# A change to a kernel

A Trainium2 kernel in Tile. Each change is traced through the code before it is run; then its result is given, and at the end why.

## The inputs

From the reference program:

~~~python
D_MODEL = 1024
BATCH = 1
SEQ = 1024
DEPTH = 1
D_MIX = D_MODEL
HEAD_DIM = 64
N_Q_HEADS = (D_MIX // 2) // HEAD_DIM
N_KV_HEADS = 2
Q_PER_KV = N_Q_HEADS // N_KV_HEADS
D_ATTN = N_Q_HEADS * HEAD_DIM
D_KV = N_KV_HEADS * HEAD_DIM
WINDOW = 128
ATTN_BLOCK = 128
ROPE_THETA = 10000.0
D_S5 = D_MIX // 4
S5_GROUP = 16
S5_GROUPS = D_S5 // S5_GROUP
S5_STATE = 64
D_LRU = D_MIX - D_ATTN - D_S5
LRU_HEADS = 4
LRU_HEAD_DIM = D_LRU // LRU_HEADS
LRU_CONV = 4
LRU_C = 8.0
D_IN = D_ATTN + 2 * D_KV + D_S5 + 2 * D_LRU
SPLITS = (D_ATTN, D_ATTN + D_KV, D_ATTN + 2 * D_KV, D_ATTN + 2 * D_KV + D_S5, D_ATTN + 2 * D_KV + D_S5 + D_LRU)
D_FF = ((8 * D_MODEL // 3 + 127) // 128) * 128
FFN_CONV = 3
ALPHA = (2 * DEPTH) ** 0.25
BETA = (8 * DEPTH) ** -0.25
LN_EPS = 1e-5
RMS_EPS = 1e-6
kernel_name = 'hymba_swa_s5_rglru_deepnorm_trunk'
_first_inputs = setup_inputs
_narrow_inputs = setup_inputs
~~~

The reference program's inputs, by name, type and shape:

~~~text
x: float32 [1, 1024, 1024]
w_in: float32 [1, 1024, 1536]
b_in: float32 [1, 1536]
attn_sinks: float32 [1, 8]
s5_a_re: float32 [1, 16, 64]
s5_a_im: float32 [1, 16, 64]
s5_b_re: float32 [1, 16, 64, 16]
s5_b_im: float32 [1, 16, 64, 16]
s5_c_re: float32 [1, 16, 16, 64]
s5_c_im: float32 [1, 16, 16, 64]
s5_d: float32 [1, 256]
s5_log_dt: float32 [1, 16]
s5_glu_w: float32 [1, 256, 256]
s5_glu_b: float32 [1, 256]
lru_conv_w: float32 [1, 4, 256]
lru_conv_b: float32 [1, 256]
lru_wx: float32 [1, 4, 64, 64]
lru_bx: float32 [1, 256]
lru_wa: float32 [1, 4, 64, 64]
lru_ba: float32 [1, 256]
lru_a_param: float32 [1, 256]
mix_norm_g: float32 [1, 1024]
w_out: float32 [1, 1024, 1024]
b_out: float32 [1, 1024]
ln1_g: float32 [1, 1024]
ln1_b: float32 [1, 1024]
ffn_w_gate: float32 [1, 1024, 2816]
ffn_w_up: float32 [1, 1024, 2816]
ffn_conv_w: float32 [1, 3, 2816]
ffn_conv_b: float32 [1, 2816]
ffn_w_down: float32 [1, 2816, 1024]
ln2_g: float32 [1, 1024]
ln2_b: float32 [1, 1024]
~~~

## The kernel

This version passes the check below. Parts that the changes do not touch are left out, as marked.

~~~python
import itertools
import math
from contextlib import contextmanager
from contextlib import ExitStack
import concourse.bass as bass
import concourse.tile as tile
from concourse import mybir
from concourse._compat import with_exitstack
F32 = mybir.dt.float32
F32R = mybir.dt.float32r
I32 = mybir.dt.int32
AF = mybir.ActivationFunctionType
ALU = mybir.AluOpType
MULT, ADD, SUB, MAX, MIN = ALU.mult, ALU.add, ALU.subtract, ALU.max, ALU.min
AHEAD = 1
LAG = (0, 2, 3, 7)
NPRE = 17
ROUND = (0, 4, 1, 2, 5, 3)
NA, MS_BY = 0, "pppp"
WARM = 3
FIRST = ((0, 1), (0, 2), (1, 1), (1, 2), (2, 1), (2, 2), (0, 3))
CUT, SUMS_BY, PARTS_BY = 2, "pvpppvvp", "vvvppvvv"
ORDER = ('xr0', 'xr0', 'xr1', 'gg0', 'xr1', 'gg0', 'k0', 'gg1', 'k0', 'gg1', 'q0', 'q1', 'q0', 'q1', 'v0', 'q3', 'q2', 'q2', 'q3', 'v0')
AGENDA = {
    "ap": (91, 99, 101, 101, 101, 102, 102, 102, 102, 102, 103, 113),
    "q3": (24, 28, 28),
    "ms": (16, 19, 32, 40),
    "raw": (44, 142, 209),
    "q1": (13, 14, 14),
    "q0": (12, 12, 14),
    "zl": (22, 24, 24, 26, 30, 32, 34, 34),
    "w": (21, 40, 41, 48, 83, 83),
    "s5": (2, 2, 4, 4, 6, 6, 6, 9, 9, 11, 12, 12, 13, 29),
    "lru0": (3, 7, 10, 12, 12, 12, 12, 13, 15, 34),
    "xb": (103, 103, 104, 105, 105, 106, 107, 111),
    "v": (20, 26),
    "lru1": (9, 12, 12, 14, 17, 18, 20, 30, 34, 44),
    "q2": (17, 22, 26),
    "k": (10, 10, 11),
    "zi": (24, 30, 30, 34, 38, 40, 42, 42),
    "xp": (111, 111, 111, 112, 115, 116, 117, 118, 118, 119),
}
L = 1024
D = 1024
NK = D // 128
NB = L // 128
NFF = 22
NG = 16
CH = 16
NS = 64
NP = NG // 2
T5 = 8
NC5 = L // T5
ALPHA = 2.0 ** 0.25
LN_EPS = 1e-5
RMS_EPS = 1e-6
MAGIC = 12582912.0
LN2_HI = 0.693359375
LN2_LO = -2.12194440e-4
PI2_1 = 6.28125
PI2_2 = 0.0019340515136718750
PI2_3 = 1.2556659146e-06
ROWS = [("b_in", 12), ("s5_glu_b", 2), ("lru_conv_w", 8), ("lru_conv_b", 2), ("lru_bx", 2), ("lru_ba", 2),
        ("lru_a_param", 2), ("mix_norm_g", 8), ("ln1_g", 8), ("ln1_b", 8), ("ffn_conv_w", 66), ("ffn_conv_b", 22)]
ROW0 = {}
# ... lines 66 to 69 left out
NROWS = _r
class Trunk:
    def __init__(self, ctx, tc, I):
        self.tc, self.nc, self.I = tc, tc.nc, I
        self.wq, self.wraw, self.wpair = [], {}, {}
        self.sq = {}
        self.n_load = self.n_split = self.n_got = 0
        P = lambda name, bufs, **kw: ctx.enter_context(tc.tile_pool(name=name, bufs=bufs, **kw))
        self.cst = P("cst", 1)
        self.sm = P("sm", 1)
        self.s4 = P("s4", 47)
        self.yp = P("yp", 3)
        self.ps_ = P("ps", 8, space=bass.MemoryType.PSUM)
        self.dr = P("dr", 1, space=bass.MemoryType.DRAM)
    def big(self, shape, name, dt=F32):
        return self.s4.tile(shape, dt, tag="s4", name=name)
    def ps(self, shape, name):
        return self.ps_.tile(shape, F32, tag="ps", name=name)
    def small(self, shape, name, dt=F32):
        n = 4
        for s in shape[1:]:
            n *= s
        for lim, bufs in ((64, 64), (512, 12)):
            if n <= lim:
                return self.sm.tile(shape, dt, tag=f"sm{lim}", name=name, bufs=bufs)
        return self.big(shape, name, dt)
    def T(self, out, in_):
        k = in_.shape[0]
        self.nc.tensor.transpose(out, in_, self.ident[:k, :k])
    def col(self, name, i=0):
        j = ROW0[name] + i
        return self.cols[:, j:j + 1]
    def split(self, hi, lo, src, scale=None, e=None):
        nc = self.nc
        e = e or nc.vector
        if scale is None:
            self.hi = nc.scalar.activation(hi, src, AF.Copy)
            e.tensor_tensor(out=lo, in0=src, in1=hi.bitcast(F32), op=SUB)
        else:
            nc.scalar.activation(hi, src, AF.Copy, scale=scale)
            nc.vector.scalar_tensor_tensor(out=lo, in0=src, scalar=scale, in1=hi.bitcast(F32), op0=MULT, op1=SUB)
    @contextmanager
    def after(self, ins):
        if ins is None:
            yield
            return
        bb = self.nc.cur_bb.bb.instructions
        last = bb[-1]
        yield
        bb = self.nc.cur_bb.bb.instructions
        k = next(i for i in reversed(range(len(bb))) if bb[i] is last) + 1
        dep = mybir.DependencyInfo(mybir.DependencyClass.NoSync, mybir.DependencyReason.DATA)
        for i in bb[k:]:
            self.tc.add_manual_dep(i, ins.name, dep, reason="after")
    def mm3(self, out, a, b, first, last, more=False):
        nc = self.nc
        (ah, al), (bh, bl) = a, b
        self.mm = nc.tensor.matmul(out, ah, bh, start=first, stop=False, skip_group_check=more)
        nc.tensor.matmul(out, ah, bl, start=False, stop=False, skip_group_check=more)
        nc.tensor.matmul(out, al, bh, start=False, stop=last, skip_group_check=more)
    def wplan(self, *units):
        self.wq.extend(units)
    def w_cols(self, name, f):
        return self.I[name][f], None
    def w_rows(self, name, kt, scale=None):
        return self.I[name][0, kt * 128:(kt + 1) * 128, :], scale
    def wload(self, n):
        while self.n_load < min(n, len(self.wq)):
            src, _ = self.wq[self.n_load]
            raw = self.big(list(src.shape), "wraw")
            self.nc.sync.dma_start(out=raw, in_=src)
            self.wraw[self.n_load] = raw
            self.n_load += 1
    def wsplit(self, n):
        while self.n_split < min(n, len(self.wq)):
            i = self.n_split
            self.wload(i + 1)
            raw = self.wraw.pop(i)
            sh = list(raw.shape)
            hi, lo = self.big(sh, "whi", F32R), self.big(sh, "wlo", F32R)
            sc = self.wq[i][1]
            self.split(hi, lo, raw, sc and self.col(*sc))
            self.wpair[i] = (hi, lo)
            self.n_split += 1
    def wget(self, ahead=2):
        i = self.n_got
        self.n_got += 1
        self.wsplit(i + 1 + ahead)
        self.wload(self.n_split + 2)
        return self.wpair.pop(i)
    def consts(self):
        nc, I = self.nc, self.I
        c = self.cst.tile([128, 392 + NROWS], F32, name="pack")
        nc.sync.dma_start(out=c, in_=I["pack"])
        self.ident, self.mask = c[:, 0:128], c[:, 128:384]
        self.sinks, self.cols = c[:, 384:392], c[:, 392:392 + NROWS]
        self.ones = self.cst.tile([128, 2], F32, name="ones")
        nc.gpsimd.memset(self.ones, 1.0)
        self.mhalf = self.cst.tile([128, 8], F32, name="mhalf")
        nc.gpsimd.memset(self.mhalf, -0.5)
    def acc_exp(self, out, x, nm):
        nc = self.nc
        v = nc.vector
        sh = list(x.shape)
        t = lambda s, dt=F32: self.small(sh, f"{nm}_{s}", dt)
        xc, n, r, p, e = t("x"), t("n"), t("r"), t("p"), t("e", I32)
        v.tensor_scalar(xc, x, -87.0, 88.0, MAX, MIN)
        v.tensor_scalar(n, xc, 1.4426950408889634, MAGIC, MULT, ADD)
        v.tensor_scalar(n, n, MAGIC, None, SUB)
        v.scalar_tensor_tensor(r, n, -LN2_HI, xc, MULT, ADD)
        v.scalar_tensor_tensor(r, n, -LN2_LO, r, MULT, ADD)
        v.tensor_scalar(p, r, 1.0 / 5040, None, MULT)
        for k in (720, 120, 24, 6, 2, 1):
            v.scalar_tensor_tensor(p, p, 1.0 / k, r, ADD, MULT)
        v.tensor_scalar(e, n, 127.0, 8388608.0, ADD, MULT)
        v.scalar_tensor_tensor(out, p, 1.0, e.bitcast(F32), ADD, MULT)
    def cmul(self, orr, oi, a, b, shape, nm, eng=None, eng2=None):
        e = eng or self.nc.vector
        e2 = eng2 or e
        (ar, ai), (br, bi) = a, b
# ... lines 190 to 195 left out
        e.tensor_tensor(out=t1, in0=ai, in1=bi, op=MULT)
        e.tensor_tensor(out=orr, in0=orr, in1=t1, op=SUB)
        e2.tensor_tensor(out=oi, in0=ar, in1=bi, op=MULT)
        e2.tensor_tensor(out=t2, in0=ai, in1=br, op=MULT)
        e2.tensor_tensor(out=oi, in0=oi, in1=t2, op=ADD)
    def s5_loads(self):
        nc, I = self.nc, self.I
        self.s5p = self.big([128, 536], "s5pack")
        nc.sync.dma_start(out=self.s5p, in_=I["s5_pack"])
        self.s5dd = self.big([2 * CH, NP, CH], "s5dd")
        nc.sync.dma_start(out=self.s5dd, in_=I["s5_dd"])
    def s5(self, ud):
        nc, I = self.nc, self.I
        v, po, S = nc.vector, nc.gpsimd, self.small
        prm = self.s5p[:, 0:24]
        br, bi, Cr, Ci = (self.s5p[:, 24 + i * 128:152 + i * 128].rearrange("p (r c) -> p r c", c=CH) for i in range(4))
# ... lines 212 to 214 left out
        lam_re = S([128, NP], "s5lr")
        v.tensor_scalar(lam_re, a_re, -1e-4, None, MIN)
        ang, n, r = S([128, NP], "s5ang"), S([128, NP], "s5n"), S([128, NP], "s5r")
        v.tensor_tensor(out=ang, in0=dt, in1=lam_im, op=MULT)
        v.tensor_scalar(n, ang, 1.0 / (2 * math.pi), MAGIC, MULT, ADD)
        v.tensor_scalar(n, n, MAGIC, None, SUB)
        v.scalar_tensor_tensor(r, n, -PI2_1, ang, MULT, ADD)
        v.scalar_tensor_tensor(r, n, -PI2_2, r, MULT, ADD)
        v.scalar_tensor_tensor(r, n, -PI2_3, r, MULT, ADD)
        v.tensor_scalar(r, r, math.pi, -math.pi, MIN, MAX)
        x = S([128, NP], "s5x")
        v.tensor_tensor(out=x, in0=dt, in1=lam_re, op=MULT)
        yield
        snh, sn, cs, q = S([128, NP], "s5snh"), S([128, NP], "s5sn"), S([128, NP], "s5cs"), S([128, NP], "s5q")
        nc.scalar.activation(snh, r, AF.Sin, scale=0.5)
        nc.scalar.activation(sn, r, AF.Sin)
        decay = S([128, NP], "s5dec")
# ... lines 232 to 252 left out
        for m in (1, 2, 4):
            sh = [128, NP, m]
            self.cmul(Pr[:, :, m + 1:2 * m + 1], Pi[:, :, m + 1:2 * m + 1],
                      (Pr[:, :, 1:m + 1], Pi[:, :, 1:m + 1]),
                      (Pr[:, :, m:m + 1].to_broadcast(sh), Pi[:, :, m:m + 1].to_broadcast(sh)), sh, f"s5p{m}")
        v.tensor_scalar(nr, Pr[:, :, 1], 1.0, None, SUB)
        v.tensor_tensor(out=cr, in0=nr, in1=lam_re, op=MULT)
        v.tensor_tensor(out=t, in0=Pi[:, :, 1], in1=lam_im, op=MULT)
# ... lines 261 to 263 left out
        v.tensor_tensor(out=t, in0=nr, in1=lam_im, op=MULT)
        v.tensor_tensor(out=ci, in0=ci, in1=t, op=SUB)
        v.tensor_tensor(out=ci, in0=ci, in1=den, op=MULT)
        sh = [128, NP, CH]
        Br, Bi = S(sh, "s5Br"), S(sh, "s5Bi")
        self.cmul(Br, Bi, (br, bi), (cr.unsqueeze(2).to_broadcast(sh), ci.unsqueeze(2).to_broadcast(sh)), sh, "s5bb")
        yield
        sh = [128, NP, T5, CH]
        pw = lambda X, o: X[:, :, o:o + T5].unsqueeze(3).to_broadcast(sh)
        bc = lambda X: X.unsqueeze(2).to_broadcast(sh)
        CAr, CAi = self.big(sh, "s5CAr"), self.big(sh, "s5CAi")
# ... lines 275 to 295 left out
        WT = []
# ... lines 297 to 316 left out
        CA = []
# ... lines 318 to 361 left out
        U, H = self.s5U, []
# ... lines 363 to 392 left out
        dy = self.dr.tile([NG, CH, T5, NC5], F32, name="dy")
        yg = []
        for h in range(2):
            Y = self.big([128, 8, NC5], f"s5Y{h}")
# ... lines 397 to 440 left out
    def s5_bounce(self, h, ud):
        nc = self.nc
        nc.sync.dma_start(out=self.du[h * 8:h * 8 + 8].rearrange("g c j t -> (g c) (j t)"),
                          in_=ud.rearrange("p j t -> p (j t)"))
        Ut = self.big([128, 8, NC5], f"s5U{h}")
        for k in range(T5):
            nc.sync.dma_start(out=Ut[k * CH:(k + 1) * CH],
                              in_=self.du[h * 8:h * 8 + 8, :, T5 - 1 - k, :].rearrange("g c t -> c g t"))
        self.s5U.append(Ut)
# ... lines 450 to 454 left out
            pt = self.ps([128, 4, 128], "xp")
# ... lines 456 to 463 left out
    def quads(self, n):
        return tuple([self.big([128, 2, 512], f"{n}{s}", F32R) for _ in range(4)] for s in "hl")
    def proj_half(self, W, X, hf, nm):
        hi, lo = W
        p = self.ps([128, 512], nm)
        xh, xl = X[hf]
        for k in range(NK):
            j, i = divmod(k, 2)
            self.mm3(p, (hi[:, k, :], lo[:, k, :]), (xh[j][:, i, :], xl[j][:, i, :]), k == 0, k == NK - 1)
        return p
    def in_half(self, W, f, hf, t, func=AF.Identity):
        p = self.proj_half(W, self.X, hf, "pin")
        self.nc.scalar.activation(t[:, hf * 512:(hf + 1) * 512], p, func, bias=self.col("b_in", f))
    def lru_setup(self):
        nc, I = self.nc, self.I
        v, S = nc.vector, self.small
        lw = self.cst.tile([128, 2, 2, 128], F32, name="lw")
# ... lines 481 to 498 left out
        self.lc = self.cst.tile([128, 2], F32, name="lc")
        self.lnc = self.cst.tile([128, 2], F32, name="lnc")
        v.tensor_scalar(self.lc, sp, 4.0, None, MULT)
        v.tensor_scalar(self.lnc, sp, -4.0, None, MULT)
        self.lb = self.cst.tile([128, 4], F32, name="lb")
        self.lh = [self.cst.tile([128, 1], F32, name=f"lh{i}") for i in range(2)]
        j = ROW0["lru_bx"]
        v.tensor_scalar(self.lb, self.cols[:, j:j + 4], 0.5, None, MULT)
    def lru(self, xr, hf):
# ... lines 508 to 511 left out
        T = [{}, {}]
        xcs = []
        def conv(i):
            if i == 0:
                xcs.append(self.big([128, 2, 512], "lxc"))
            xc = xcs[0][:, i]
            cw = lambda k: self.col("lru_conv_w", 2 * k + i)
            v.tensor_scalar(xc, xr[i][:, s], cw(3), self.col("lru_conv_b", i), MULT, ADD)
            for k in (2, 1, 0):
                d = 3 - k
                a = 0 if hf else d
                v.scalar_tensor_tensor(xc[:, a:], xr[i][:, o + a - d:o + 512 - d], cw(k), xc[:, a:], MULT, ADD)
            T[i]["xc"] = xc
        def gates(i):
            xc = T[i]["xc"]
            g = self.big([128, 2, 512], "lg")
            for q, w, b in ((0, self.lw[1], self.lb[:, 2 + i:3 + i]), (1, self.lw[0], self.lb[:, i:i + 1])):
                p = self.ps([128, 512], "lp")
                nc.tensor.matmul(p, w[:, i, :], xc, start=True, stop=True)
                nc.scalar.activation(g[:, q], p, AF.Tanh, scale=0.5, bias=b)
            am = self.big([128, 2, 512], "lam")
            c, n = self.lc[:, i:i + 1], self.lnc[:, i:i + 1]
            nc.scalar.activation(am[:, 0], g[:, 0], AF.Exp, scale=n, bias=n)
            nc.scalar.activation(g[:, 0], g[:, 0], AF.Tanh, scale=c, bias=c)
            nc.scalar.activation(am[:, 1], am[:, 0], AF.Square)
            T[i].update(g=g, am=am)
        def mids(i):
            t = T[i]
            v.scalar_tensor_tensor(t["am"][:, 1], t["am"][:, 1], 1.0, t["g"][:, 0], ADD, MULT)
            v.scalar_tensor_tensor(t["g"][:, 1], t["g"][:, 1], 1.0, t["xc"], ADD, MULT)
# ... lines 542 to 552 left out
        for i in range(2):
            m = T[i]["am"][:, 1]
            nc.scalar.activation(m, m, AF.Sqrt)
            if hf == 0:
                nc.gpsimd.memset(m[:, 0:1], 1.0)
        yield
        for i in range(2):
# ... lines 560 to 572 left out
    def rope0(self, t):
        sw = self.big([128, L], "rsw")
        for q in range(4):
            o = (q ^ 1) * 32
            self.nc.sync.dma_start(out=sw[q * 32:q * 32 + 32, :], in_=t[o:o + 32, :])
        return sw
    def rope1(self, t, sw):
        nc = self.nc
        nc.vector.tensor_tensor(out=t, in0=t, in1=self.cos, op=MULT)
        nc.gpsimd.tensor_tensor(out=sw, in0=sw, in1=self.sin, op=MULT)
        nc.vector.tensor_tensor(out=t, in0=t, in1=sw, op=ADD)
    def halves(self, t, nm):
        hi, lo = self.big([128, L], nm + "h", F32R), self.big([128, L], nm + "l", F32R)
        self.split(hi, lo, t)
        return hi, lo
    def stack_k(self, hl):
        self.kd = []
        for g in range(2):
            ts = [self.big([128, L], f"kd{g}", F32R) for _ in range(2)]
            for t, x in zip(ts, hl):
                for q in range(2):
                    self.nc.sync.dma_start(out=t.bitcast(F32)[q * 64:q * 64 + 64, :],
                                           in_=x.bitcast(F32)[g * 64:g * 64 + 64, :])
            self.kd.append(ts)
    def stack_q(self, hl):
        dma = self.nc.sync.dma_start
        b = self.big([128, L], "qb", F32R)
        h, l, o = (t.bitcast(F32) for t in hl + (b,))
        dma(out=o[0:64, :], in_=h[64:128, :])
        dma(out=o[64:128, :], in_=l[64:128, :])
        dma(out=h[64:128, :], in_=l[0:64, :])
        self.q += [hl[0], b]
    def turn(self, t, nm):
        sw = self.rope0(t)
        yield
        self.rope1(t, sw)
        hl = self.halves(t, nm)
        yield
        (self.stack_k if nm == "k" else self.stack_q)(hl)
        yield
    def v_tok(self, vt, h):
        if h == 0:
            self.v = [[self.big([128, NB, 2, 64], "vtok", F32R) for _ in range(2)] for _ in range(2)]
            for t in self.v[0] + self.v[1]:
                self.nc.gpsimd.memset(t.bitcast(F32)[:, :, 0], 0.0)
        pt = self.ps([128, 4, 128], "vp")
        for i in range(4):
            tb = h * 4 + i
            self.T(pt[:, i, :], vt[:, tb * 128:(tb + 1) * 128])
        for g in range(2):
            self.split(*(x[:, h * 4:h * 4 + 4, 1] for x in self.v[g]), pt[:, :, g * 64:g * 64 + 64])
    def at0(self, u):
        nc = self.nc
        v = nc.vector
        S = self.small
        tb, g = u["u"]
        qs = slice(tb * 128, (tb + 1) * 128)
        s0 = 0 if tb else 128
        k0 = tb * 128 - 128 + s0
        pr = [self.ps([128, 2, 256], f"sc{q}") for q in range(2)]
        for j in range(4):
            for i, k in enumerate(self.kd[g]):
                nc.tensor.matmul(pr[j // 2][:, j % 2, s0:], self.q[4 * g + j][:, qs], k[:, k0:k0 + 256 - s0],
                                 start=i == 0, stop=i == 1)
        sm = self.big([128, 4, 256], "smx")
        mx, dn, es = S([128, 4], "mx"), S([128, 4], "dn"), S([128, 4], "es")
        sk = self.sinks[:, g * 4:g * 4 + 4]
        for hp in range(2):
            for q in range(2):
                j = hp * 2 + q
                v.tensor_tensor_reduce(out=sm[:, j, s0:], in0=pr[hp][:, q, s0:], in1=self.mask[:, s0:], scale=1.0,
                                       scalar=-3.0e38, op0=ADD, op1=MAX, accum_out=mx[:, j:j + 1])
        v.scalar_tensor_tensor(mx, mx, 0.125, sk, MULT, MAX)
        v.tensor_tensor(out=es, in0=sk, in1=mx, op=SUB)
        v.tensor_scalar(mx, mx, -1.0, None, MULT)
        for j in range(4):
            nc.scalar.activation(sm[:, j, s0:], sm[:, j, s0:], AF.Exp, scale=0.125, bias=mx[:, j:j + 1],
                                 accum_out=dn[:, j:j + 1])
        nc.scalar.activation(es, es, AF.Exp)
        v.tensor_tensor(out=dn, in0=dn, in1=es, op=ADD)
        v.reciprocal(dn, dn)
        for j in range(NA):
            nc.scalar.activation(sm[:, j, s0:], sm[:, j, s0:], AF.Copy, scale=dn[:, j:j + 1])
        p = sm[:, NA:, s0:]
        nc.gpsimd.tensor_tensor(out=p, in0=p, in1=dn[:, NA:].unsqueeze(2).to_broadcast([128, 4 - NA, 256 - s0]), op=MULT)
        u.update(sm=sm, cs=(0, 1) if tb else (1,))
    def at1(self, u):
        sm = u.pop("sm")
        pT = u["pT"] = [self.big([128, 2, 4, 128], "pT", F32R) for _ in range(2)]
        for c in u["cs"]:
            pt = self.ps([128, 4, 128], "ptp")
            for j in range(4):
                self.T(pt[:, j, :], sm[:, j, c * 128:(c + 1) * 128])
            self.split(pT[0][:, c], pT[1][:, c], pt)
    def at2(self, u):
        nc, (tb, g), cs = self.nc, u["u"], u["cs"]
        ph, pl = u.pop("pT")
        py = self.ps([128, 2, 128], "py")
        vh, vl = (x[:, tb - 1:tb + 1] if tb else x[:, 0:1] for x in self.v[g])
        mms = [(q, i, v, p[:, c, q::2]) for q in range(2) for i, c in enumerate(cs) for v, p in ((vh, ph), (vh, pl), (vl, ph))]
        for n, (q, i, v, p) in enumerate(mms[6 * len(cs) // 2:-1] + mms[:3 * len(cs)] + mms[-1:]):
            w = v[:, i, 0 if q else 1:].rearrange("p z d -> p (z d)")
            nc.tensor.matmul(py if q else py[0:64], w, p, start=n == 0, stop=n + 1 == len(mms))
        c = slice(tb % 4 * 128, (tb % 4 + 1) * 128)
        hi, lo = (X[2 * g + tb // 4][:, :, c] for X in self.MA)
        nc.scalar.activation(hi, py, AF.Copy)
        nc.vector.tensor_tensor(out=lo, in0=py, in1=hi.bitcast(F32), op=SUB)
        y = self.yp.tile([128, 2, 128], F32, tag="y", name="y")
        nc.scalar.activation(y, py, AF.Square)
        s = self.small([128, 128], "ysq")
        nc.gpsimd.tensor_tensor(out=s, in0=y[:, 0], in1=y[:, 1], op=ADD)
        if g:
            nc.gpsimd.tensor_tensor(out=s, in0=s, in1=self.ss_a.pop(tb), op=ADD)
        self.ss_a[tb] = s
    def at3(self, u):
        nc, (tb, g) = self.nc, u["u"]
        if g:
            p = self.ps([128, 1], "ssp")
            nc.tensor.matmul(p, self.ss_a.pop(tb), self.ones[:, 0:1], start=True, stop=True)
            a = self.small([128, 1], "ssq")
            nc.vector.tensor_scalar(a, p, ALPHA ** 2 / 512, ALPHA ** 2 * RMS_EPS, MULT, ADD)
            self.rsqrt(self.r[0][:, tb:tb + 1], a)
    def sumsq0(self, ys, key):
        sq = self.big([128, 2, 512], "sq")
        for i, y in enumerate(ys):
            self.nc.scalar.activation(sq[:, i], y, AF.Square)
        self.nc.gpsimd.tensor_tensor(out=sq[:, 0], in0=sq[:, 0], in1=sq[:, 1], op=ADD)
        self.sq[key] = sq
    def sumsq1(self, key, n, r):
        nc = self.nc
        sq = self.sq.pop(key)
        p = self.ps([128, 4], "ssp")
        for t in range(4):
            nc.tensor.matmul(p[:, t:t + 1], sq[:, 0, t * 128:(t + 1) * 128], self.ones[:, 0:1], start=True, stop=True)
        a = self.small([128, 4], "ssa")
        nc.vector.tensor_scalar(a, p, ALPHA ** 2 / n, ALPHA ** 2 * RMS_EPS, MULT, ADD)
        self.rsqrt(r, a)
    def rsqrt(self, r, a):
        self.pow(r, a)
        self.newton(r, a)
    def pow(self, r, a):
        self.nc.gpsimd.tensor_tensor(out=r, in0=a, in1=self.mhalf[:, :a.shape[1]], op=ALU.pow)
    def newton(self, r, a):
        v = self.nc.vector
        t = self.small(list(a.shape), "rst")
        if a.shape[1] == 1:
            v.scalar_tensor_tensor(t, r, a, r, MULT, MULT)
        else:
            v.tensor_tensor(out=t, in0=r, in1=a, op=MULT)
            v.tensor_tensor(out=t, in0=t, in1=r, op=MULT)
        v.tensor_scalar(t, t, -0.5, 1.5, MULT, ADD)
        v.tensor_tensor(out=r, in0=r, in1=t, op=MULT)
    def bcast(self, name):
        t = self.big([128, D], name)
        self.nc.sync.dma_start(out=t, in_=self.I[name].to_broadcast([128, D]))
        return t
    def z_load(self, tb):
        z = self.big([128, D], f"z{tb}")
        self.nc.sync.dma_start(out=z, in_=self.I["x"][0, tb * 128:(tb + 1) * 128, :])
        self.z.append(z)
    def z_init(self, tb):
        z = self.z[tb]
        self.nc.gpsimd.tensor_tensor(out=z, in0=z, in1=self.bo, op=ADD)
    def out_group(self, kts, W, M, r, tb):
        nc = self.nc
        mh, ml = M
        c = slice(tb % 4 * 128, (tb % 4 + 1) * 128)
        for h in range(2):
            s = slice(h * 512, (h + 1) * 512)
            p = self.ps([128, 512], "po")
            for i, kt in enumerate(kts):
                j, e = 2 * (kt // 2 % 2) + tb // 4, kt % 2
                self.mm3(p, (mh[j][:, e, c], ml[j][:, e, c]), (W[i][0][:, s], W[i][1][:, s]), i == 0, i == len(kts) - 1)
            nc.vector.scalar_tensor_tensor(self.z[tb][:, s], p, r[:, tb:tb + 1], self.z[tb][:, s], MULT, ADD)
    def ln_stats(self, bn, eps, sqrt=False):
        v, S = self.nc.vector, self.small
        mv, r = S([128, 2], "mv"), S([128, 1], "rs")
        v.bn_aggr(mv, bn)
        a = S([128, 1], "lna")
        v.tensor_scalar(a, mv[:, 1:2], eps, None, ADD)
        if sqrt:
            self.nc.scalar.activation(r, a, AF.Sqrt)
            v.reciprocal(r, r)
        else:
            self.pow(r, a)
        return mv, a, r
    def x1_block(self, tb):
        nc = self.nc
        po = nc.gpsimd
        h, src = tb // 4, self.z[tb]
        nc.sync.dma_start(out=self.x1d[tb], in_=src)
# ... lines 764 to 770 left out
        for q in range(2):
            pt = self.ps([128, 4, 128], "xp")
            for i in range(4):
                k = q * 4 + i
                self.T(pt[:, i, :], src[:, k * 128:(k + 1) * 128])
            for j in range(2):
                f = self.F[q, h][j][:, c]
                for i in range(2):
                    k = q * 4 + 2 * j + i
                    nc.scalar.activation(f[:, i, :], pt[:, 2 * j + i, :], AF.Identity, scale=self.col("ln1_g", k),
                                         bias=self.col("ln1_b", k))
                if (q, h) != (0, 1):
                    hi, lo = (X[j][:, c] for X in self.B["b", q, h])
                    nc.scalar.activation(hi, f, AF.Copy)
                    po.tensor_tensor(out=lo, in0=f, in1=hi.bitcast(F32), op=SUB)
    def x1_blocks(self):
        for tb in range(NB):
            self.x1_block(tb)
            yield
    def t_blocks(self):
        cs = (0, CUT), (CUT, 4)
        eng = {"v": self.nc.vector, "p": self.nc.gpsimd}
        for i, c in enumerate(cs):
            for j, t in enumerate((1, 3, 2, 4)):
                self.x1_sums(t, c, eng[SUMS_BY[4 * i + j]])
            yield
        for i, t in enumerate((2, 1, 3, 4)):
            for j, c in enumerate(cs):
                self.x1_parts(t, c, eng[PARTS_BY[2 * i + j]])
                yield
    def raw_steps(self):
        while True:
            self.raws(self.n_raw + 1)
            yield
    def part_steps(self):
        while True:
            self.a_parts(self.n_part + 1)
            yield
    def x1_sums(self, n, c, e):
        a, b, o = {1: ((0, 1), (0, 0), (0, 0)), 2: ((1, 1), (0, 0), (1, 1)), 3: ((1, 1), (0, 1), (0, 1)),
                   4: ((1, 0), (1, 1), (1, 0))}[n]
        for j in range(2):
            a_, b_, o_ = (self.F[k][j][:, c[0]:c[1]] for k in (a, b, o))
            e.tensor_tensor(out=o_, in0=a_, in1=b_, op=SUB)
    def x1_parts(self, n, c, e):
        k = {1: (0, 0), 2: (1, 1), 3: (0, 1), 4: (1, 0)}[n]
        if ("t", n) not in self.B:
            self.B["t", n] = tuple([self.big([128, 4, 2, 128], f"xt{n}", F32R) for _ in range(2)] for _ in range(2))
        for j in range(2):
            hi, lo = (X[j][:, c[0]:c[1]] for X in self.B["t", n])
            src = self.F[k][j][:, c[0]:c[1]]
            self.nc.scalar.activation(hi, src, AF.Copy)
            e.tensor_tensor(out=lo, in0=src, in1=hi.bitcast(F32), op=SUB)
    def a_sums(self, n):
        po = self.nc.gpsimd
        (a11, a12), (a21, a22) = ((w[:, 0:4, :], w[:, 4:8, :]) for w in self.raw[n])
        s12, s34 = self.big([128, 2, 4, 128], "s12"), self.big([128, 2, 4, 128], "s34")
        s1, s2, s3, s4 = s12[:, 0], s12[:, 1], s34[:, 0], s34[:, 1]
        po.tensor_tensor(out=s1, in0=a21, in1=a22, op=ADD)
        po.tensor_tensor(out=s2, in0=s1, in1=a11, op=SUB)
        po.tensor_tensor(out=s3, in0=a11, in1=a21, op=SUB)
        po.tensor_tensor(out=s4, in0=a12, in1=s2, op=SUB)
        return {1: s1, 2: s2, 3: s3, 4: s4}
    A_OF = {1: ("a", 0, 0), 2: ("a", 0, 1), 3: ("s", 4), 4: ("a", 1, 1), 5: ("s", 1), 6: ("s", 2), 7: ("s", 3)}
    B_OF = {1: ("b", 0, 0), 2: ("b", 1, 0), 3: ("b", 1, 1), 4: ("t", 4), 5: ("t", 1), 6: ("t", 2), 7: ("t", 3)}
    def plan_ffn(self):
        order = list(FIRST)
        for n in range(NFF):
            order += [(n + (p == 0), p or 1) for p in (6, 2, 5, 7, 0, 3, 4)
                      if (n + (p == 0), p or 1) not in FIRST and (p or n + 1 < NFF)]
        self.prods, self.parts, self.raw, self.ssum, self.F, self.B = order, {}, {}, {}, {}, {}
        self.n_raw = self.n_part = 0
        self.GF = GF = [(0, 1)] + [tuple(range(i, i + 4)) for i in range(2, NFF, 4)]
        self.x1d = self.dr.tile([NB, 128, D], F32, name="x1d")
        self.hd = [self.dr.tile([128, L], F32, name=f"hd{f}") for f in range(NFF)]
    def raws(self, n):
        while self.n_raw < min(n, NFF):
            i = self.n_raw
            name = ("ffn_w_gate", "ffn_w_up")[i % 2]
            self.raw[i] = [self.big([128, NK, 128], f"raw{j}") for j in range(2)]
            for j in range(2):
                self.nc.sync.dma_start(out=self.raw[i][j], in_=self.I[name][i // 2 * 2 + j])
            self.n_raw += 1
    def a_parts(self, n):
        while self.n_part < min(n, len(self.prods)):
            s, p = self.prods[self.n_part]
            self.raws(s + 1)
            k = self.A_OF[p]
            if k[0] == "a":
                src = self.raw[s][k[1]][:, 4 * k[2]:4 * k[2] + 4, :]
            else:
                if s not in self.ssum:
                    self.ssum[s] = self.a_sums(s)
                src = self.ssum[s][k[1]]
            t = self.big([128, 2, 4, 128], "apart", F32R)
            self.split(t[:, 0], t[:, 1], src)
            self.parts[s, p] = t
            self.n_part += 1
    def product(self, s, p, ps, first):
        t = self.parts.pop((s, p))
        bh, bl = self.B[self.B_OF[p]]
        for k in range(4):
            j, i = divmod(k, 2)
            self.mm3(ps, (t[:, 0, k, :], t[:, 1, k, :]), (bh[j][:, :, i, :], bl[j][:, :, i, :]),
                     first and k == 0, k == 3, not first)
    def gate_up(self, i, S):
        nc = self.nc
        v = nc.vector
        s, p = self.prods[i]
        t = S.setdefault(s, {})
        apart = s < 3
        half = lambda n: t.setdefault(n, self.big([128, 2, 512], f"fo{n}"))
        add = lambda o, a, b: v.tensor_tensor(out=o, in0=a, in1=b, op=ADD)
        copy = lambda o, a: nc.scalar.activation(o, a, AF.Copy)
        early = p == 3 and 6 not in t
        if p in (1, 2, 7) or early:
            ps = self.ps([128, 512], "pg")
            first = True
        elif p == 6:
            ps, first = (self.ps([128, 512], "pg"), True) if apart else (t["T"], False)
        else:
            ps, first = t["Q" if p == 4 else "T"], False
        self.product(s, p, ps, first)
        if p == 1:
            copy(half("a")[:, 0], ps)
            if not apart:
                t["T"] = ps
        elif p == 2:
            add(ps, t["a"][:, 0], ps)
            self.gate_up_out(s, S, 0, 0, ps)
        elif p == 6:
            t[6], t["T"] = True, ps
            if apart:
                add(t["a"][:, 1], t["a"][:, 0], ps)
            else:
                copy(t["a"][:, 1], ps)
        elif p == 5:
            if apart:
                add(half("b")[:, 0], t["a"][:, 0], ps)
            else:
                copy(half("b")[:, 0], ps)
            if "p3" in t:
                c = t["p3"]
                nc.gpsimd.tensor_tensor(out=c, in0=c, in1=t["b"][:, 0], op=ADD)
                self.gate_up_out(s, S, 0, 1, c)
        elif p == 7:
            t["Q"] = ps
            add(t["b"][:, 1], t["b"][:, 0], ps)
            self.gate_up_out(s, S, 1, 1, t["b"][:, 1])
        elif p == 4:
            add(ps, t["a"][:, 1], ps)
            self.gate_up_out(s, S, 1, 0, ps)
        elif early:
            t["p3"] = self.big([128, 512], "fop")
            copy(t["p3"], ps)
        else:
            if apart:
                add(ps, t["a"][:, 0], ps)
            self.gate_up_out(s, S, 0, 1, ps)
    def gate_up_out(self, s, S, j, hf, x):
        nc = self.nc
        t = S[s - s % 2]
        one = slice(hf * 512, hf * 512 + 512)
        if s % 2 == 0:
            if ("c", j) not in t:
                t["c", j] = self.big([128, L], f"fc{j}")
                t["tail", j] = self.small([128, 2], "tail")
            if hf and ("done", j) not in t:
                t["wait", j] = x
                return
            self.conv(s + j, x, t["c", j], t["tail", j], hf)
            if hf == 0:
                t["done", j] = True
                if ("wait", j) in t:
                    self.conv(s + j, t.pop(("wait", j)), t["c", j], t["tail", j], 1)
        else:
            c = t["c", j]
            e = nc.gpsimd if j and hf else nc.vector
            e.tensor_tensor(out=c[:, one], in0=c[:, one], in1=x, op=MULT)
            t["n", j] = t.get(("n", j), 0) + 1
            if t["n", j] == 2:
                nc.sync.dma_start(out=self.hd[s - 1 + j], in_=c)
    def conv(self, f, g, c, tail, hf):
        nc = self.nc
        v = nc.vector
        o = hf * 512
        cw = lambda k: self.col("ffn_conv_w", NFF * k + f)
        nc.scalar.activation(c[:, o:o + 512], g, AF.Identity, scale=cw(2), bias=self.col("ffn_conv_b", f))
        if hf:
            for k, i, d in ((1, 1, 0), (0, 0, 0), (0, 1, 1)):
                x = c[:, o + d:o + d + 1]
                nc.scalar.activation(x, tail[:, i:i + 1], AF.Identity, scale=cw(k), bias=x)
        else:
            nc.scalar.activation(tail, g[:, 510:512], AF.Copy)
        for k in (1, 0):
            d = 2 - k
            v.scalar_tensor_tensor(c[:, o + d:o + 512], g[:, 0:512 - d], cw(k), c[:, o + d:o + 512], MULT, ADD)
        nc.scalar.activation(c[:, o:o + 512], c[:, o:o + 512], AF.Silu)
    D_ORDER = (1, 7, 6, 2, 5, 3, 4)
    def plan_down(self):
        self.GD = ((0, 1, 2), (3, 4, 5), (6, 7, 8))
        self.ditems = [(g, p, f) for g in range(len(self.GD)) for p in self.D_ORDER for f in self.GD[g]]
        self.draw, self.dsum, self.dparts = {}, {}, {}
        self.n_dp = 0
    def d_load(self, f, i):
        o = 2 * f + i
        for n, src in (("h", self.hd[o]), ("d", self.I["ffn_w_down"][0, o * 128:(o + 1) * 128, :])):
            if (n, f, i) not in self.draw:
                t = self.draw[n, f, i] = self.big([128, L], f"{n}{i}")
                self.nc.sync.dma_start(out=t, in_=src)
    def d_sums(self, f):
        if f in self.dsum:
            return
        po = self.nc.gpsimd
        self.d_load(f, 0)
        self.d_load(f, 1)
# ... lines 987 to 990 left out
        po.tensor_tensor(out=s[:, one], in0=h1[:, two], in1=h2[:, two], op=ADD)
        e.tensor_tensor(out=t[:, one], in0=d1[:, two], in1=d1[:, one], op=SUB)
        po.tensor_tensor(out=h1[:, two], in0=h1[:, one], in1=h1[:, two], op=SUB)
        e.tensor_tensor(out=d1[:, two], in0=d2[:, two], in1=d1[:, two], op=SUB)
    def d_parts(self, n):
        po = self.nc.gpsimd
        one, two = slice(0, 512), slice(512, 1024)
        sub = lambda o, a, b: po.tensor_tensor(out=o, in0=a, in1=b, op=SUB)
        while self.n_dp < min(n, len(self.ditems)):
            g, p, f = self.ditems[self.n_dp]
# ... lines 1001 to 1021 left out
            if p == 7:
                del R["h", f, 0], R["d", f, 0]
            elif p == 6:
                sub(s[:, two], raw("h", 1)[:, one], s[:, two])
                sub(t[:, two], raw("d", 1)[:, one], t[:, two])
            elif p == 3:
                del R["d", f, 1]
            elif p == 4:
                del R["h", f, 1], self.dsum[f]
            self.n_dp += 1
    def d_product(self, i, ps):
        g, p, f = self.ditems[i]
        a, b = self.dparts.pop((p, f))
        fs = self.GD[g]
        for c in range(4):
            s = slice(c * 128, (c + 1) * 128)
            self.mm3(ps[c], (a[:, 0, s], a[:, 1, s]), (b[:, 0], b[:, 1]), f == fs[0], f == fs[-1])
# ... lines 1039 to 1057 left out
        add = lambda o, a, e=nc.gpsimd: e.tensor_tensor(out=o, in0=o, in1=a, op=ADD)
# ... lines 1059 to 1095 left out
    def x1_load(self, tb):
        self.z[tb] = self.big([128, D], f"z{tb}")
        self.nc.sync.dma_start(out=self.z[tb], in_=self.x1d[tb])
    def down(self, H, W, tb, s):
        nc = self.nc
        c = slice(tb * 128, (tb + 1) * 128)
        p = self.ps([128, s.stop - s.start], "pd")
        for i in range(len(H)):
            self.mm3(p, (H[i][0][:, c], H[i][1][:, c]), (W[i][0][:, s], W[i][1][:, s]), i == 0, i == len(H) - 1)
        nc.vector.tensor_tensor(out=self.z[tb][:, s], in0=p, in1=self.z[tb][:, s], op=ADD)
    def run(self, out):
        self.mixers()
        self.ffn(out)
    def mixers(self):
# ... lines 1110 to 1115 left out
        self.r = [self.cst.tile([128, NB], F32, name=f"r{n}") for n in "asl"]
# ... lines 1117 to 1123 left out
        W = [tuple(self.big([128, NK, 128], f"u{n}{h}", F32R) for n in "hl") for h in range(2)]
        def load_x(hf, *qs):
            for q in qs:
                t = xs[hf, q] = self.big([128, 2, 512], "xin")
                for i in ((0, 1), (1, 2)) if (hf, q) == (0, 0) else ((0, 2),):
                    nc.sync.dma_start(out=t[:, i[0]:i[1]], in_=I["x_t"][hf, :, 2 * q + i[0]:2 * q + i[1], :])
        def load_w(h, a, b):
            if a == 0:
                ws[h] = self.big([128, NK, 128], "uraw")
            return nc.sync.dma_start(out=ws[h][:, a:b], in_=I["w_in"][6 + h][:, a:b])
        def split_x(hf, q):
            t, (hi, lo) = xs.pop((hf, q)), self.X[hf]
            for i in ((0, 1), (1, 2)) if (hf, q) == (0, 0) else ((0, 2),):
                self.split(*(x[:, i[0]:i[1]] for x in (hi[q], lo[q], t)))
        def split_w(h, a, b):
            self.split(*(x[:, a:b] for x in W[h] + (ws[h],)))
        first = load_w(0, 0, 2)
# ... lines 1141 to 1152 left out
        self.du = self.dr.tile([NG, CH, T5, NC5], F32, name="du")
        self.s5U = []
        def u_out(h, hf, p):
            nc.scalar.activation(ud[h][:, :, hf * 64:hf * 64 + 64], p.rearrange("p (c j) -> p j c", j=T5),
                                 AF.Identity, bias=self.col("b_in", 6 + h))
        def u_half(h, hf):
            u_out(h, hf, self.proj_half(W[h], self.X, hf, "pud"))
# ... lines 1160 to 1184 left out
        W = None
# ... lines 1186 to 1211 left out
        def turn(nm, i):
            yield from self.turn(done.pop((nm, i)), nm)
        def values():
            self.v_tok(at["v", 0], 0)
            yield
            self.v_tok(done.pop(("v", 0)), 1)
            yield
        def ms_split():
            MS.extend(self.quads("ms"))
            for m in range(4):
                y = (self.ys5 + self.gg)[m]
                for h in range(2):
                    j = m // 2 * 2 + h
                    self.split(MS[0][j][:, m % 2, :], MS[1][j][:, m % 2, :], y[:, h * 512:(h + 1) * 512],
                               e=nc.gpsimd if MS_BY[m] == "p" else None)
                yield
        def z_load():
            self.bo = self.bcast("b_out")
            nc.scalar.activation(self.bo, self.bo, AF.Copy, scale=1.0 / ALPHA)
            for tb in range(NB):
                self.z_load(tb)
                yield
        def z_init():
            for tb in range(NB):
                self.z_init(tb)
                yield
            del self.bo
        def w_out():
            for kts, n in (((4, 5), 1), ((6, 7), 2)):
                W = [self.wget(1), self.wget(0)]
                fill.extend((kts, W, MS, r[n], tb) for tb in range(NB))
                yield
            for i in range(4):
                self.wsplit(self.n_got + i + 1)
                yield
        gens = {"s5": gs5, "lru0": self.lru(xr, 0), "lru1": self.lru(xr, 1), "k": turn("k", 0),
                "v": values(), "q0": turn("q", 0), "q1": turn("q", 1), "q2": turn("q", 2), "q3": turn("q", 3),
                "xb": self.x1_blocks(), "raw": self.raw_steps(), "xp": self.t_blocks(), "ap": self.part_steps(),
                "zl": z_load(), "zi": z_init(), "ms": ms_split(), "w": w_out()}
        def side(t):
            with self.after(self.mm.ins):
                for n, g in gens.items():
                    for _ in range(AGENDA[n].count(t)):
                        next(g, None)
        self.side = side
        for j in range(NPRE):
# ... lines 1258 to 1261 left out
        for i in range(len(units) + LAG[-1]):
            for k in ROUND:
                if k < 4 and 0 <= i - LAG[k] < len(units):
                    stages[k](units[i - LAG[k]])
                elif k == 4 and i:
                    side(16 + 2 * i)
                elif k == 5 and NPRE + i < len(steps):
                    project(NPRE + i)
                elif k == 5 and fill:
                    self.out_group(*fill.pop(0))
        while fill:
            self.out_group(*fill.pop(0))
        Wa = [self.wget(0) for _ in range(4)]
        for tb in range(NB):
            self.out_group((0, 1, 2, 3), Wa, MA, r[0], tb)
            z = self.z[tb]
            bn = self.small([128, 2, 6], "st")
            for h in range(2):
                nc.vector.bn_stats(bn[:, h], z[:, h * 512:(h + 1) * 512])
            mv, a, rs = self.ln_stats(bn, LN_EPS / ALPHA ** 2)
            self.newton(rs, a)
            nc.vector.tensor_scalar(z, z, mv[:, 0:1], rs, SUB, MULT)
            side(100 + tb)
    def ffn(self, out):
        nc = self.nc
        S = {}
        n = len(self.prods)
        self.plan_down()
        res = self.x1_res()
        fl = range(2 * len(self.GD) * 3, NFF)
        srcs = [s for f in fl for s in (self.hd[f], self.I["ffn_w_down"][0, f * 128:(f + 1) * 128, :])]
        self.wq, self.n_load, self.n_split, self.n_got = [(s, None) for s in srcs], 0, 0, 0
        for i in range(n):
            self.a_parts(i + (1 if i < 8 else 4))
            self.gate_up(i, S)
            self.side(110 + i)
            self.raws(self.prods[min(i + 9, n - 1)][0] + 1)
            if i >= n // 3:
                next(res, None)
            if i == n - 7:
                self.d_load(0, 0)
                self.d_load(0, 1)
            if i == n - 6:
                self.d_load(1, 0)
                self.d_load(2, 0)
            if i == n - 5:
                self.d_load(1, 1)
                self.d_load(2, 1)
            if i >= n - 3:
                self.d_parts(i - n + 4)
            if n - 5 <= i < n - 2:
                self.d_sums(i - n + 5)
        self.z, self.acc = {}, {}
        nd, last = len(self.ditems), len(self.GD) - 1
        for i, (g, p, f) in enumerate(self.ditems):
            fs = self.GD[g]
            k = self.D_ORDER.index(p)
            if f == fs[0]:
                ps = [self.ps([128, 512], "pd") for _ in range(4)]
            self.d_parts(i + 4)
            self.d_product(i, ps)
            j = fs.index(f)
            if g < last:
# ... lines 1325 to 1351 left out
        HW = [self.wget(0) for _ in range(8)]
        st = {}
        def norm(tb):
# ... lines 1355 to 1359 left out
            o = self.big([128, D], "o")
            for h, e in enumerate((nc.gpsimd if tb == NB - 3 else nc.vector, nc.gpsimd)):
                s = slice(h * 512, (h + 1) * 512)
                nc.scalar.activation(z[:, s], z[:, s], AF.Identity, scale=r, bias=m)
                e.tensor_tensor(out=z[:, s], in0=z[:, s], in1=g2[:, s], op=MULT)
                e.tensor_tensor(out=o[:, s], in0=z[:, s], in1=b2[:, s], op=ADD)
# ... lines 1366 to 1370 left out
        for tb in range(NB):
# ... lines 1372 to 1374 left out
            for h, s in enumerate(cs):
                self.down(HW[0::2], HW[1::2], tb, s)
                nc.vector.bn_stats(bn[:, h], z[:, s])
                if h == 0 and tb:
                    with self.after(self.mm.ins):
                        norm(tb - 1)
            st[tb] = self.ln_stats(bn, LN_EPS, True)
        mv, a, r = st[tb]
        for s in hs:
            nc.vector.scalar_tensor_tensor(z[:, s], z[:, s], mv[:, 0:1], g2[:, s], SUB, MULT)
        self.newton(r, a)
        o = self.big([128, D], "o")
# ... lines 1387 to 1389 left out
@with_exitstack
def trunk_kernel(ctx: ExitStack, tc: tile.TileContext, ins, out):
    Trunk(ctx, tc, ins).run(out)
def lay_out(inputs):
    import numpy as np
# ... lines 1395 to 1399 left out
    d = qi + 128 - si
    mask = np.where((d >= 0) & (d < 128), 0.0, -1.0e30).astype(f32)
    g = {n: np.asarray(inputs[n]) for n in _INS}
    cols = np.concatenate([g[n].reshape(-1, 128) for n, _ in ROWS]).T
    sinks = np.broadcast_to(g["attn_sinks"], (128, 8))
    pair = lambda a: a.reshape(NP, 128, -1).transpose(1, 0, 2)
    ldt = np.repeat(g["s5_log_dt"][0], NS).reshape(NP, 128).T
# ... lines 1407 to 1422 left out
    out.update({
# ... lines 1424 to 1427 left out
        "cos": np.tile(cos, (4, 1)), "sin": np.concatenate([-sin, sin, -sin, sin]),
    })
    return {n: np.ascontiguousarray(a) for n, a in out.items()}
_INS = ['x', 'w_in', 'b_in', 'attn_sinks', 's5_a_re', 's5_a_im', 's5_b_re', 's5_b_im', 's5_c_re', 's5_c_im',
# ... lines 1432 to 1434 left out
_OUTS = [((1, 1024, 1024), 'float32')]
def kernel(**inputs):
# ... lines 1437 to 1442 left out
    arrays, ins, outs = {}, {}, []
    for name, a in lay_out(inputs).items():
        arrays[f"in_{name}_dram"] = a
        ins[name] = nc.dram_tensor(f"in_{name}_dram", a.shape, _mybir.dt.from_np(a.dtype), kind="ExternalInput").ap()
    for i, (shape, dtype) in enumerate(_OUTS):
        dt = _mybir.dt.from_np(_np.dtype(dtype))
        outs.append(nc.dram_tensor(f"out_{i}_dram", shape, dt, kind="ExternalOutput").ap())
# ... lines 1450 to 1455 left out
~~~

## The check

Each version is built for the chip and then run in the instruction-level simulator with its race detector on. The run must end, and the outputs must be finite and agree with the reference within bounds. A version can fail by a data race, a semaphore race, a deadlock, NaN or inf, wrong values, a read of memory that it has not written, or a refusal by the build. The simulator fills memory that was never written with NaN and refuses most reads of bytes that still belong to an earlier tile. Tile gives a tile its slot at its first write; tiles of one tag take their slots in the order in which the code first writes them, while other ready work may be reordered; a deadlock over slots is found when the kernel is built.

## Change 1, to the kernel above

~~~diff
--- before.py
+++ after.py
@@ -16,9 +16,9 @@
 LAG = (0, 2, 3, 7)
 NPRE = 17
 ROUND = (0, 4, 1, 2, 5, 3)
-NA, MS_BY = 0, "pppp"
+MS_BY = "pppp"
 WARM = 3
-FIRST = ((0, 1), (0, 2), (1, 1), (1, 2), (2, 1), (2, 2), (0, 3))
+FIRST = ((0, 1), (0, 2), (1, 1), (1, 2), (2, 1), (2, 2), (0, 3), (0, 6), (1, 6), (0, 5), (1, 5), (0, 7), (1, 7), (1, 3), (0, 4), (1, 4))
 CUT, SUMS_BY, PARTS_BY = 2, "pvpppvvp", "vvvppvvv"
 ORDER = ('xr0', 'xr0', 'xr1', 'gg0', 'xr1', 'gg0', 'k0', 'gg1', 'k0', 'gg1', 'q0', 'q1', 'q0', 'q1', 'v0', 'q3', 'q2', 'q2', 'q3', 'v0')
 AGENDA = {
@@ -38,7 +38,7 @@
     "q2": (17, 22, 26),
     "k": (10, 10, 11),
     "zi": (24, 30, 30, 34, 38, 40, 42, 42),
-    "xp": (111, 111, 111, 112, 115, 116, 117, 118, 118, 119),
+    "xp": (111, 111, 111, 112, 115, 116, 118, 119, 121, 122),
 }
 L = 1024
 D = 1024
@@ -162,7 +162,9 @@
         c = self.cst.tile([128, 392 + NROWS], F32, name="pack")
         nc.sync.dma_start(out=c, in_=I["pack"])
         self.ident, self.mask = c[:, 0:128], c[:, 128:384]
-        self.sinks, self.cols = c[:, 384:392], c[:, 392:392 + NROWS]
+        self.cols = c[:, 392:392 + NROWS]
+        self.nsinks = self.cst.tile([128, 8], F32, name="nsinks")
+        nc.gpsimd.tensor_scalar(self.nsinks, c[:, 384:392], -1.0, None, MULT)
         self.ones = self.cst.tile([128, 2], F32, name="ones")
         nc.gpsimd.memset(self.ones, 1.0)
         self.mhalf = self.cst.tile([128, 8], F32, name="mhalf")
@@ -635,26 +637,21 @@
                 nc.tensor.matmul(pr[j // 2][:, j % 2, s0:], self.q[4 * g + j][:, qs], k[:, k0:k0 + 256 - s0],
                                  start=i == 0, stop=i == 1)
         sm = self.big([128, 4, 256], "smx")
-        mx, dn, es = S([128, 4], "mx"), S([128, 4], "dn"), S([128, 4], "es")
-        sk = self.sinks[:, g * 4:g * 4 + 4]
-        for hp in range(2):
-            for q in range(2):
-                j = hp * 2 + q
-                v.tensor_tensor_reduce(out=sm[:, j, s0:], in0=pr[hp][:, q, s0:], in1=self.mask[:, s0:], scale=1.0,
-                                       scalar=-3.0e38, op0=ADD, op1=MAX, accum_out=mx[:, j:j + 1])
-        v.scalar_tensor_tensor(mx, mx, 0.125, sk, MULT, MAX)
-        v.tensor_tensor(out=es, in0=sk, in1=mx, op=SUB)
-        v.tensor_scalar(mx, mx, -1.0, None, MULT)
+        mx, dn = S([128, 4], "mx"), S([128, 4], "dn")
+        k1 = max(s0, 1)
+        sk = self.nsinks[:, g * 4:g * 4 + 4]
+        nc.scalar.activation(sm[:, :, k1 - 1:k1], sk.unsqueeze(2), AF.Copy)
         for j in range(4):
-            nc.scalar.activation(sm[:, j, s0:], sm[:, j, s0:], AF.Exp, scale=0.125, bias=mx[:, j:j + 1],
+            v.tensor_tensor_reduce(out=sm[:, j, k1:], in0=pr[j // 2][:, j % 2, k1:], in1=self.mask[:, k1:], scale=-0.125,
+                                   scalar=sk[:, j:j + 1], op0=ADD, op1=MIN, accum_out=mx[:, j:j + 1])
+        for j in range(4):
+            nc.scalar.activation(sm[:, j, k1 - 1:], sm[:, j, k1 - 1:], AF.Exp, scale=-1.0, bias=mx[:, j:j + 1],
                                  accum_out=dn[:, j:j + 1])
-        nc.scalar.activation(es, es, AF.Exp)
-        v.tensor_tensor(out=dn, in0=dn, in1=es, op=ADD)
         v.reciprocal(dn, dn)
-        for j in range(NA):
-            nc.scalar.activation(sm[:, j, s0:], sm[:, j, s0:], AF.Copy, scale=dn[:, j:j + 1])
-        p = sm[:, NA:, s0:]
-        nc.gpsimd.tensor_tensor(out=p, in0=p, in1=dn[:, NA:].unsqueeze(2).to_broadcast([128, 4 - NA, 256 - s0]), op=MULT)
+        p = sm[:, :, s0:]
+        if not s0:
+            nc.gpsimd.memset(sm[:, :, 0:1], 0.0)
+        nc.gpsimd.tensor_tensor(out=p, in0=p, in1=dn.unsqueeze(2).to_broadcast([128, 4, 256 - s0]), op=MULT)
         u.update(sm=sm, cs=(0, 1) if tb else (1,))
     def at1(self, u):
         sm = u.pop("sm")
@@ -835,7 +832,7 @@
     B_OF = {1: ("b", 0, 0), 2: ("b", 1, 0), 3: ("b", 1, 1), 4: ("t", 4), 5: ("t", 1), 6: ("t", 2), 7: ("t", 3)}
     def plan_ffn(self):
         order = list(FIRST)
-        for n in range(NFF):
+        for n in range(2, NFF):
             order += [(n + (p == 0), p or 1) for p in (6, 2, 5, 7, 0, 3, 4)
                       if (n + (p == 0), p or 1) not in FIRST and (p or n + 1 < NFF)]
         self.prods, self.parts, self.raw, self.ssum, self.F, self.B = order, {}, {}, {}, {}, {}
@@ -878,7 +875,6 @@
         v = nc.vector
         s, p = self.prods[i]
         t = S.setdefault(s, {})
-        apart = s < 3
         half = lambda n: t.setdefault(n, self.big([128, 2, 512], f"fo{n}"))
         add = lambda o, a, b: v.tensor_tensor(out=o, in0=a, in1=b, op=ADD)
         copy = lambda o, a: nc.scalar.activation(o, a, AF.Copy)
@@ -886,29 +882,20 @@
         if p in (1, 2, 7) or early:
             ps = self.ps([128, 512], "pg")
             first = True
-        elif p == 6:
-            ps, first = (self.ps([128, 512], "pg"), True) if apart else (t["T"], False)
         else:
             ps, first = t["Q" if p == 4 else "T"], False
         self.product(s, p, ps, first)
         if p == 1:
             copy(half("a")[:, 0], ps)
-            if not apart:
-                t["T"] = ps
+            t["T"] = ps
         elif p == 2:
             add(ps, t["a"][:, 0], ps)
             self.gate_up_out(s, S, 0, 0, ps)
         elif p == 6:
-            t[6], t["T"] = True, ps
-            if apart:
-                add(t["a"][:, 1], t["a"][:, 0], ps)
-            else:
-                copy(t["a"][:, 1], ps)
+            t[6] = True
+            copy(t["a"][:, 1], ps)
         elif p == 5:
-            if apart:
-                add(half("b")[:, 0], t["a"][:, 0], ps)
-            else:
-                copy(half("b")[:, 0], ps)
+            copy(half("b")[:, 0], ps)
             if "p3" in t:
                 c = t["p3"]
                 nc.gpsimd.tensor_tensor(out=c, in0=c, in1=t["b"][:, 0], op=ADD)
@@ -924,8 +911,6 @@
             t["p3"] = self.big([128, 512], "fop")
             copy(t["p3"], ps)
         else:
-            if apart:
-                add(ps, t["a"][:, 0], ps)
             self.gate_up_out(s, S, 0, 1, ps)
     def gate_up_out(self, s, S, j, hf, x):
         nc = self.nc
@@ -1297,7 +1282,8 @@
             self.side(110 + i)
             self.raws(self.prods[min(i + 9, n - 1)][0] + 1)
             if i >= n // 3:
-                next(res, None)
+                with self.after(self.mm.ins):
+                    next(res, None)
             if i == n - 7:
                 self.d_load(0, 0)
                 self.d_load(0, 1)
~~~

### Trace

1. The hunks, in order.
 - Constants: `NA` goes. `FIRST` grows from 7 to 16 entries and now holds every product of s=0 and s=1 in an interleaved order.
 - `AGENDA["xp"]`: the last four ticks move from 117, 118, 118, 119 to 118, 119, 121, 122.
 - `consts`: `self.sinks` is replaced by a new tile `nsinks` [128, 8] in pool `cst`, written by GpSimd.
 - `at0`: the sink becomes one extra column of `sm` at `k1 - 1`; the reduction works on negated, scaled scores; `es` goes; a memset of column 0 is added.
 - `plan_ffn`: the loop starts at n=2.
 - `gate_up`: the `apart` path goes, so for s<3 the PSUM tile of p=1 is kept as `t["T"]`.
 - `ffn`: `next(res, None)` is wrapped in `self.after(self.mm.ins)`.

2. `nsinks`: is it written before it is read, is it legal, and does it fit? The pack DMA writes `c`, then `nc.gpsimd.tensor_scalar(self.nsinks, c[:, 384:392], -1.0, None, MULT)` reads SBUF and writes SBUF, with no PSUM operand. The printed space per partition is: s4 47*4096 = 192512; sm 4096 + 6144 = 10240; yp 3072; pack (392+142)*4 = 2136; lw 2048; ones, mhalf, lc, lnc, lb, lh and r together about 176. That makes about 210184 against about 212,800, and 32 more bytes leave roughly 2.5 KB. Any unprinted tiles in `cst` already fitted, though their size is not visible. The sum shows no overflow.

3. `at0` with tb=0: s0=128 and k1=128. The ACT copy writes `sm[:, :, 127:128]` from `sk.unsqueeze(2)`, and both are [128, 4, 1]. The reduce writes columns 128..255. Exp reads 127..255, all of them written. `p` is 128..255, and `at1` transposes only c=1, which is 128..255. Columns 0..126 are never read.

4. `at0` with tb=3: s0=0 and k1=1. Column 0 receives the negated sink and the reduce covers 1..255. Does dropping score column 0 lose a key? In the mask, d = qi + 128 - 0 >= 128, so column 0 is masked for every query. Exp turns it into exp(sink - max), which `dn` needs. The matmul must not see it, and `nc.gpsimd.memset(sm[:, :, 0:1], 0.0)` follows Exp and precedes the multiply. Tile orders Exp against memset by their shared bytes. Memset and multiply are both on GpSimd, and each core serves its own 16 partitions of each instruction, so no core reads what another wrote.

5. Arithmetic: with the scale applied to the masked sum, `sm` = -(s+mask)/8, and `mx` = min(-sink, those) = -max. `scale=-1.0, bias=mx` then gives exp(s/8 - max). A masked entry is +1.25e29 before Exp and 0 after it. `scalar=sk[:, j:j+1]` is a [P, 1] fp32 operand starting at partition 0, like the other operands. The Trainium skill says VectorE can read a [P, 1] scalar operand; whether this builder method accepts one there is not shown. The removed `es` chain had no other consumer.

6. Order of products. `FIRST` by index i: 0 (0,1), 1 (0,2), 2 (1,1), 3 (1,2), 4 (2,1), 5 (2,2), 6 (0,3), 7 (0,6), 8 (1,6), 9 (0,5), 10 (1,5), 11 (0,7), 12 (1,7), 13 (1,3), 14 (0,4), 15 (1,4). From n=2 come (2,6), (2,5), (2,7), (3,1), (2,3), (2,4) and so on. The total is 16 + 5 for s=2 + 19*7 = 154 = 22*7, so no product is lost or doubled.

7. Are the `xp` parts ready in time? Steps of `t_blocks`: 111 gives both sums and t2's first part, 112 t2's second, 115 and 116 t1, 118 and 119 t3, 121 and 122 t4. `side(110 + i)` runs after `gate_up(i)`. p=6 uses t2 at i=7, p=5 uses t1 at i=9 (done at i=6), p=7 uses t3 at i=11 (done at i=9), p=4 uses t4 at i=14 (done at i=12). All are in time.

8. PSUM sums without `apart`, for s=1: T = P1 at i=2, P1+P6 at i=8 (copied to a1), P1+P6+P5 at i=10 (copied to b0), plus P3 at i=13, written out. s=0 takes `early` at i=6 and adds b0 to `p3` at i=9. The sums agree with the removed forms. Long-lived banks at i=12 are T of s=1, T of s=2, Q of s=0 and Q of s=1: four of eight, each tile one 2 KiB bank, so no start flag of another group clears their bits.

9. Does the output side tolerate the new order? The tile `t["c", j]` belongs to the even s. `conv` fills it, and the odd s multiplies into it. Take j=0: hf=0 is filled at i=1 and multiplied at i=3; hf=1 is filled at i=9 by `self.gate_up_out(s, S, 0, 1, c)` and multiplied at i=13. Both are in order.

10. Take j=1. At i=11, (0,7) calls `self.gate_up_out(s, S, 1, 1, t["b"][:, 1])`. `("c", 1)` is not in t, so `self.big([128, L], f"fc{j}")` creates the tile with no write. Then `if hf and ("done", j) not in t` is true, so `t["wait", j] = x` is set and the call returns. Nothing has been written to c.

11. At i=12, (1,7) calls `gate_up_out(1, S, 1, 1, ...)`. Is there a deferral for the odd s? The `wait` branch sits only under `if s % 2 == 0`. The else branch runs at once: `c = t["c", j]`, e is GpSimd because j and hf are both 1, and `e.tensor_tensor(out=c[:, one], in0=c[:, one], in1=x, op=MULT)` reads columns 512..1023 of c. The first `conv` on this tile comes only at i=14, when (0,4) calls hf=0 and then pops `wait` for hf=1. The multiply at i=12 is therefore both the first read and the first write of the tile, and it reads bytes nobody wrote under that name.

12. Could the scheduler move the multiply after conv? Both touch the same bytes and the multiply is earlier in program order, so tracked dependencies keep it first. In the old order (0,4) stood in the n=0 group, before (1,7) of n=1. For n>=2 the whole even group still precedes the odd one's p=7, so only the pair 0/1 is hit. If the read were let through, conv at i=14 would overwrite the half with plain Silu, and the up factor for that half would be lost at the `hd` DMA.

13. The `after` around `next(res, None)` adds only NoSync edges from later instructions to an earlier matmul. `x1_res` is left out, so its body cannot be judged. It starts at i = 51, well after i=12.

14. Weighing: the attention rewrite closes on the printed lines, apart from the unseen builder check on the pointer scalar. The fault at i=12 is certain on every schedule: half of `fc1` is read before any write. The slot comes from the well-used `s4` tag, so it holds an earlier tile's bytes or the NaN fill. The lost factor would come later. The forecast is a refused read of unwritten or stale memory.

Verdict before the run: it reads memory that it has not written, or goes out of bounds (chance of passing: 3 in 100).

### Result

The version read memory that it had not written, or went out of bounds.

~~~text
RuntimeError: Attempt to read data for sbuf tensor fc1_4054 (id: 576) accessed memory that's potentially conflicting with
  - s12_3336 (line 85, id: 494)
~~~

## Trying a fix

Step 11 found it: fc1_4054 (id 576) is `t["c", 1]`, multiplied by (1,7) before any `conv`; s12_3336 (id 494) is the earlier tile whose bytes remain. A repair must run (0,4) before (1,7), after t4's parts; `FIRST` set the order.

~~~diff
--- before.py
+++ after.py
@@ -19,5 +19,5 @@
 MS_BY = "pppp"
 WARM = 3
-FIRST = ((0, 1), (0, 2), (1, 1), (1, 2), (2, 1), (2, 2), (0, 3), (0, 6), (1, 6), (0, 5), (1, 5), (0, 7), (1, 7), (1, 3), (0, 4), (1, 4))
+FIRST = ((0, 1), (0, 2), (1, 1), (1, 2), (2, 1), (2, 2), (0, 3), (0, 6), (1, 6), (0, 5), (1, 5), (0, 7), (1, 3), (0, 4), (1, 7), (1, 4))
 CUT, SUMS_BY, PARTS_BY = 2, "pvpppvvp", "vvvppvvv"
 ORDER = ('xr0', 'xr0', 'xr1', 'gg0', 'xr1', 'gg0', 'k0', 'gg1', 'k0', 'gg1', 'q0', 'q1', 'q0', 'q1', 'v0', 'q3', 'q2', 'q2', 'q3', 'v0')
~~~

(0,4) at i=13 fills both halves of `fc1` before (1,7) multiplies at i=14. Tick 122 finishes t4 after i=12, just in time. (1,4) still follows (1,7), and Q of s=1 opens only after Q of s=0 is consumed, so banks ease. `s34` of s=1 lives one part longer, a small slot risk. Hidden faults in the left-out `x1_res` or in the attention values remain possible. Chance of passing: 85 in 100.

The patched version passed the check.

The pass bears out the cause: with (0,4) ahead of (1,7), both halves are filled before the multiply. The patched version was not run on a chip. The patch cures the fault: the multiply now comes after `conv` and waits for it. It gives up only the chosen order of three products, and leaves t4 no spare step before i=13. The "must" of the try is too strict: a deferral in the odd branch of `gate_up_out`, holding the multiply until `conv` has filled that half, would also mend it.

## Why change 1 failed

The rule comes from the code: the even row's `conv` must fill `t["c", 1]` before the odd row multiplies into it. Before the change, `plan_ffn` placed (0,4) in the n=0 group, ahead of (1,7).

The output on a chip would be wrong too (not run): `conv` at i=14 rewrites the half, (1,4) triggers the DMA, and `hd[1]` gets plain Silu without the up factor in that half.

The trace in hindsight. Steps 10 and 11 decided it: the deferral exists only under `if s % 2 == 0`. Step 12 correctly ruled out a rescue by reordering and gave the lost factor.

The result settles step 2's space doubt and step 5's doubt about the `[P, 1]` scalar in `tensor_tensor_reduce`: the build accepted both. The patched version's pass supports, in the simulator, the attention rewrite and the `after` around `next(res, None)`, which rested on the left-out `x1_res` in step 13. Step 7's ticks were left as they are, and the patch still fits them: t4 is complete after i=12 and (0,4) uses it at i=13.

To carry over. When a change interleaves the products of paired rows that share an output tile, trace each shared half and check that its filling call, including one deferred through a stored value, precedes the partner's in-place update. If a product moves earlier, recheck the ticks that prepare its operands.
